# Two-layer trunk: attention, convolution, recurrence, product-key experts and gated projection

A Trainium2 kernel in Tile, and a series of changes to it. Each change is traced through the code, then its result is given.

The kernel keeps the residual `h` in SBUF for 256 tokens and runs `layer` twice: three mixing branches, a product-key expert block, then a gated projection. Weights stream in through `load` on the sync queue, and `split` cuts each 1024-column half into `hi` and `lo` tiles, which `mm3` multiplies in three matmuls per product. In the expert block `route`, `soften` and `turn` pick the experts and their gates, `hot` builds one-hot tiles, and `place` multiplies them into a gate matrix that is staged in SBUF and stored to the DRAM tile `gd`. `u_pass` runs 64 times, and `v_pass`, which trails it by `RUN_AHEAD` passes, reads the gates back and accumulates into four `acc` banks. The tile framework derives every semaphore from the tile accesses and hands out each tag's slots at first write.

## The inputs

The reference program's inputs, by name, type and shape:

~~~text
x: float32 [1, 256, 1024]
p: float32 [2, 1, 256, 256]
norm_mix: float32 [2, 1024]
w_in: float32 [2, 1024, 9728]
attn_sinks: float32 [2, 16]
conv_w: float32 [2, 3, 1024]
rec_conv_w: float32 [2, 4, 1024]
rec_conv_b: float32 [2, 1024]
w_rgate: float32 [2, 4, 256, 256]
b_rgate: float32 [2, 1024]
w_igate: float32 [2, 4, 256, 256]
b_igate: float32 [2, 1024]
lru_lambda: float32 [2, 1024]
w_branch: float32 [2, 3, 1024, 1024]
w_out: float32 [2, 1024, 1024]
norm_ffn: float32 [2, 1024]
w_peer_q: float32 [2, 1024, 2048]
peer_sub_keys: float32 [2, 2, 128, 128]
peer_u: float32 [2, 16384, 1024]
peer_v: float32 [2, 16384, 1024]
norm_ple: float32 [2, 1024]
w_ple_gate: float32 [2, 1024, 1024]
w_ple_proj: float32 [2, 256, 1024]
norm_final: float32 [1024]
~~~

## The kernel

This version passes the check below.

~~~python
from contextlib import ExitStack
import concourse.bass as bass
import concourse.tile as tile
from concourse import mybir
from concourse._compat import with_exitstack
F32 = mybir.dt.float32
F32R = mybir.dt.float32r
F16 = mybir.dt.float16
I32 = mybir.dt.int32
U32 = mybir.dt.uint32
AF = mybir.ActivationFunctionType
OP = mybir.AluOpType
AX = mybir.AxisListType
PSUM = bass.MemoryType.PSUM
DRAM = bass.MemoryType.DRAM
P = 128
T = 256
KT = 8
NL = 2
HEADS = 8
TOPK = 16
NPAIR = 64
G_START = 9
RUN_AHEAD = 27
TG = 8
GPAD = 16
SG = 16
AHEAD = 200
GS = 2.0 ** 15
EPS = 1e-6
NEG = -1e30
PERM = [0, 4, 1, 5, 2, 6, 3, 7, 8, 12, 9, 13, 10, 14, 11, 15]
ROW_LEN = [16 // (i + 1) for i in range(16)]
ROW_START = [sum(ROW_LEN[:i]) for i in range(16)]
NCAND = sum(ROW_LEN)
C_Q, C_K, C_V = 0, 1024, 1280
C_CB, C_CC, C_CX, C_RX, C_RY, C_G = 1536, 2560, 3584, 4608, 5632, 6656
V_MIX, V_FFN, V_PLE = 0, 8, 16
V_CONV, V_RCONV, V_RB = 24, 48, 80
V_BR, V_BI, V_LAM, V_SINK = 88, 96, 104, 112
V_LAYER = 128
V_FINAL = NL * V_LAYER
V_START = V_FINAL + 8
V_KEYS = V_START + 16
V_ALL = V_KEYS + NL * 256
def plan():
    out = []
    def cols(name, c0, n):
        for c in range(n):
            for k in range(KT):
                out.append((name, k * P, c0 + c * P))
    cols("w_in", C_K, 2)
    cols("q", 0, 8)
    for k in range(KT):
        for m in range(2):
            out.append(("w_in", k * P, C_V + m * P))
    for j in range(0, KT, 2):
        cols("w_in", C_CX + j * P, 2)
        cols("w_in", C_CC + j * P, 2)
        cols("w_in", C_CB + j * P, 2)
    for j in range(0, KT, 2):
        cols("w_in", C_RX + j * P, 2)
        cols("w_in", C_RY + j * P, 2)
    for n in range(3):
        for j in range(0, KT, 2):
            cols("w_in", C_G + n * 1024 + j * P, 2)
            if n == 0:
                for name in ("w_rgate", "w_igate"):
                    for jo in range(2):
                        for ki in range(2):
                            out.append((name, (j // 2, ki * P), jo * P))
            cols("b%d" % n, j * P, 2)
    cols("w_out", 0, 8)
    cols("w_peer_q", 0, 16)
    for c in range(8):
        for k in range(2):
            out.append(("w_ple_proj", k * P, c * P))
    cols("w_ple_gate", 0, 8)
    return out
@with_exitstack
def trunk_kernel(ctx: ExitStack, tc: tile.TileContext, xT, pT, vecs, wmix, wu, wv, outT, dbg=None, layers=NL):
    nc = tc.nc
    pool = lambda name, bufs, **kw: ctx.enter_context(tc.tile_pool(name=name, bufs=bufs, **kw))
    cst = pool("cst", 1)
    raws = pool("raws", 3)
    parts = pool("parts", 3)
    xp = pool("xp", 4)
    act = pool("act", 7)
    big = pool("big", 3)
    work = pool("work", 2)
    small = pool("small", 2)
    psum = pool("psum", 2, space=PSUM)
    dram = pool("dram", 2, space=DRAM)
    def acc_bank(name, shape=(P, 2, T)):
        return psum.tile(list(shape), F32, name=name, tag="acc", bufs=4)
    def mm_bank(name, shape=(P, 2, T)):
        return psum.tile(list(shape), F32, name=name, tag="mm", bufs=2)
    def aux_bank(name, shape=(P, 2, T)):
        return psum.tile(list(shape), F32, name=name, tag="aux", bufs=2)
    h = cst.tile([P, KT, T], F32, name="h")
    vec = cst.tile([P, V_ALL], F32, name="vec")
    first = raws.tile([P, 2048], F32, name="first", tag="raw")
    with tc.high_priority(offset=100000):
        nc.scalar.dma_start(vec[:, :V_KEYS], vecs[:, :V_KEYS])
        nc.sync.dma_start(h[:, 0:2, :], xT[:, 0:2, :])
        nc.sync.dma_start(first[:, 0:512], wmix[0, 0, :, 0:512])
        nc.sync.dma_start(h[:, 2:4, :], xT[:, 2:4, :])
        nc.sync.dma_start(first[:, 512:1024], wmix[0, 0, :, 512:1024])
        nc.sync.dma_start(h[:, 4:8, :], xT[:, 4:8, :])
        nc.sync.dma_start(first[:, 1024:], wmix[0, 0, :, 1024:])
    nc.scalar.dma_start(vec[:, V_KEYS:], vecs[:, V_KEYS:])
    ones = cst.tile([P, P], F32, name="ones")
    nc.gpsimd.memset(ones, 1.0)
    ident = cst.tile([P, P], F32, name="ident")
    nc.gpsimd.affine_select(ident, ones, pattern=[[-1, P]], compare_op=OP.is_equal, fill=0.0, base=0, channel_multiplier=1)
    mask = cst.tile([P, 2, P], F32, name="mask")
    nc.gpsimd.memset(mask, 0.0)
    nc.gpsimd.affine_select(mask[:, 0, :], mask[:, 0, :], pattern=[[1, P]], compare_op=OP.is_gt, fill=NEG, base=0, channel_multiplier=-1)
    nc.gpsimd.affine_select(mask[:, 1, :], mask[:, 1, :], pattern=[[-1, P]], compare_op=OP.is_ge, fill=NEG, base=0, channel_multiplier=1)
    iota_i = cst.tile([P, P, TG], F16, name="iota_i")
    nc.gpsimd.iota(iota_i, pattern=[[1, P], [0, TG]], base=0, channel_multiplier=0, allow_small_or_imprecise_dtypes=True)
    iota_k = cst.tile([P, TOPK], F32, name="iota_k")
    nc.gpsimd.iota(iota_k, pattern=[[1, TOPK]], base=0, channel_multiplier=0, allow_small_or_imprecise_dtypes=True)
    eps = cst.tile([P, 1], F32, name="eps")
    nc.gpsimd.memset(eps, EPS)
    count = [0]
    pool_share = [(0, 1)]
    def split(src, name, cuts=1):
        with tc.high_priority(offset=AHEAD):
            hi = parts.tile([P, 1024], F32R, name=name + "h", tag="hi")
            lo = parts.tile([P, 1024], F32R, name=name + "l", tag="lo")
            a, b = pool_share[0]
            count[0] += 1
            eng = nc.gpsimd if count[0] * a // b != (count[0] - 1) * a // b else nc.vector
            for c in range(cuts):
                s = slice(c * 1024 // cuts, (c + 1) * 1024 // cuts)
                nc.scalar.copy(hi[:, s], src[:, s])
                eng.tensor_sub(lo[:, s], src[:, s], hi[:, s].bitcast(F32))
        return hi, lo
    def load(src, name):
        with tc.high_priority(offset=AHEAD):
            raw = raws.tile([P, 2048], F32, name=name, tag="raw")
            nc.sync.dma_start(raw, src)
        return raw
    class Stream:
        def __init__(self, l):
            self.l, self.n, self.raw, self.cur = l, 0, None, None
        def next(self, w=1):
            if self.n % 16 == 0:
                self.raw = load(wmix[self.l, self.n // 16], "w%d_%d" % (self.l, self.n // 16)) if self.l or self.n else first
            if self.n % 8 == 0:
                o = self.n % 16 * P
                self.cur = split(self.raw[:, o : o + 1024], "w%d_%d" % (self.l, self.n // 8), 1 if self.l or self.n else 2)
            o = self.n % 8 * P
            self.n += w
            return self.cur[0][:, o : o + w * P], self.cur[1][:, o : o + w * P]
    def mm3(out, w, xh, xl, start, stop, **kw):
        nc.tensor.matmul(out, w[0], xh, start=start, stop=False, **kw)
        nc.tensor.matmul(out, w[0], xl, start=False, stop=False, **kw)
        nc.tensor.matmul(out, w[1], xh, start=False, stop=stop, **kw)
    def pair(st, x, name, bank=mm_bank, k=KT):
        ps = bank(name)
        for c in range(2):
            for kt in range(k):
                mm3(ps[:, c, :], st.next(), x[0][:, kt, :], x[1][:, kt, :], kt == 0, kt == k - 1)
        return ps
    def new_x(name):
        return [xp.tile([P, KT, T], F32R, name=name + s, tag="x") for s in "hl"]
    def sumsq(j, sq, name):
        if j == 0:
            nc.scalar.activation(sq, h[:, 0:2, :], AF.Square)
        else:
            t = work.tile([P, 2, T], F32, name=name + "s%d" % j, tag="w2b")
            nc.scalar.activation(t, h[:, j : j + 2, :], AF.Square)
            nc.vector.tensor_add(sq, sq, t)
    def rms(sq, name):
        ps = aux_bank(name + "ps")
        for c in range(2):
            nc.tensor.matmul(ps[:, 0, :], ones, sq[:, c, :], start=c == 0, stop=c == 1)
        rstd = small.tile([P, T], F32, name=name + "r", tag="rstd")
        nc.scalar.activation(rstd, ps[:, 0, :], AF.Sqrt, bias=eps, scale=1.0 / 1024)
        nc.vector.reciprocal(rstd, rstd)
        return rstd
    def norm(g0, name):
        xg = new_x(name + "g")
        sq = work.tile([P, 2, T], F32, name=name + "sq", tag="w2a")
        for k in range(KT):
            g = vec[:, g0 + k : g0 + k + 1]
            nc.scalar.activation(xg[0][:, k, :], h[:, k, :], AF.Copy, scale=g)
            nc.vector.scalar_tensor_tensor(xg[1][:, k, :], h[:, k, :], g, xg[0][:, k, :].bitcast(F32), op0=OP.mult, op1=OP.subtract)
        for k in range(0, KT, 2):
            sumsq(k, sq, name)
        return xg, rms(sq, name)
    def scaled(g0, rstd, name, ks=range(KT), xs=None):
        xs = xs or new_x(name + "s")
        for k in ks:
            g = vec[:, g0 + k : g0 + k + 1]
            t = work.tile([P, T], F32, name=name + "t%d" % k, tag="w2a")
            nc.vector.scalar_tensor_tensor(t, h[:, k, :], g, rstd, op0=OP.mult, op1=OP.mult)
            nc.scalar.copy(xs[0][:, k, :], t)
            nc.vector.tensor_sub(xs[1][:, k, :], t, xs[0][:, k, :].bitcast(F32))
        return xs
    sp4 = cst.tile([P, NL, KT], F32, name="sp4")
    def decay_rates():
        lam = cst.tile([P, NL, KT], F32, name="lam")
        for l in range(NL):
            nc.vector.tensor_copy(lam[:, l, :], vec[:, l * V_LAYER + V_LAM : l * V_LAYER + V_LAM + KT])
        ex = cst.tile([P, NL, KT], F32, name="ex")
        tt = cst.tile([P, NL, KT], F32, name="tt")
        nc.vector.tensor_scalar(ex, lam, -1.0, None, op0=OP.mult)
        nc.vector.tensor_tensor(ex, ex, lam, op=OP.min)
        nc.scalar.activation(ex, ex, AF.Exp)
        nc.vector.tensor_scalar(tt, ex, 2.0, None, op0=OP.add)
        nc.vector.reciprocal(tt, tt)
        nc.vector.tensor_mul(ex, ex, tt)
        s2 = cst.tile([P, NL, KT], F32, name="s2")
        nc.vector.tensor_mul(s2, ex, ex)
        nc.vector.tensor_scalar(tt, s2, 1.0 / 17, 1.0 / 15, op0=OP.mult, op1=OP.add)
        for n in (13, 11, 9, 7, 5, 3, 1):
            nc.vector.tensor_mul(tt, tt, s2)
            nc.vector.tensor_scalar(tt, tt, 1.0 / n, None, op0=OP.add)
        nc.vector.tensor_mul(tt, tt, ex)
        nc.vector.tensor_scalar(sp4, lam, -1.0, 0.0, op0=OP.mult, op1=OP.max)
        nc.vector.scalar_tensor_tensor(sp4, tt, 2.0, sp4, op0=OP.mult, op1=OP.add)
        nc.vector.tensor_scalar(sp4, sp4, -4.0, None, op0=OP.mult)
    def rb(rstd):
        return rstd[:, None, :].to_broadcast([P, 2, T])
    def store(dst, src, n=2):
        nc.scalar.copy(dst[0], src)
        nc.vector.tensor_sub(dst[1], src, dst[0].bitcast(F32))
    def new_big(name, dt=F32, shape=(P, KT, T)):
        return big.tile(list(shape), dt, name=name, tag="big")
    def new_act(name, dt=F32, shape=(P, KT, T)):
        return act.tile(list(shape), dt, name=name, tag="act")
    def t2(name, shape, dt=F32):
        return work.tile(list(shape), dt, name=name, tag="t2", bufs=3)
    def dump(name, ap):
        if dbg and name in dbg:
            nc.sync.dma_start(dbg[name], ap)
    def layer(l):
        V = l * V_LAYER
        st = Stream(l)
        L = "L%d" % l
        pool_share[0] = (0, 1)
        x1g, r1 = norm(V + V_MIX, L + "n1")
        kT = work.tile([P, 2, T], F32, name=L + "kT", tag="wph")
        ps = pair(st, x1g, L + "k")
        nc.vector.tensor_mul(kT, ps, rb(r1))
        qT = new_big(L + "qT")
        for j in range(0, KT, 2):
            ps = pair(st, x1g, L + "q%d" % j)
            nc.vector.tensor_mul(qT[:, j : j + 2, :], ps, rb(r1))
        x1 = scaled(V + V_MIX, r1, L + "n1")
        ps = mm_bank(L + "v", (P, 2, 256))
        for kt in range(KT):
            w = st.next(2)
            for b in range(2):
                s = slice(b * P, (b + 1) * P)
                first, last = kt == 0 and b == 0, kt == KT - 1
                nc.tensor.matmul(ps[:, b, :], x1[0][:, kt, s], w[0], start=first, stop=False, skip_group_check=True)
                nc.tensor.matmul(ps[:, b, :], x1[0][:, kt, s], w[1], start=False, stop=False, skip_group_check=True)
                nc.tensor.matmul(ps[:, b, :], x1[1][:, kt, s], w[0], start=False, stop=last, skip_group_check=True)
        vt = work.tile([P, 2, 256], F32, name=L + "vt", tag="wpl")
        nc.scalar.copy(vt, ps)
        attn = [new_act(L + "at" + s, F32R) for s in "hl"]
        for b in range(2):
            nk = b + 1
            for kt in range(2):
                es, dgs = [], []
                ee = xp.tile([P, 2, 4, nk * P], F32, name=L + "e%d%d" % (b, kt), tag="x")
                for kv in (2 * kt, 2 * kt + 1):
                    n = L + "a%d%d" % (b, kv)
                    r0 = kv % 2 * 64
                    e = ee[:, kv % 2]
                    mx = small.tile([P, 4], F32, name=n + "m", tag="mx", bufs=4)
                    den = small.tile([P, 4], F32, name=n + "d", tag="den", bufs=4)
                    sk = small.tile([P, 4], F32, name=n + "s", tag="sk", bufs=4)
                    sinks = vec[:, V + V_SINK + 8 * kt : V + V_SINK + 8 * kt + 8].rearrange("p (g two) -> p g two", two=2)[:, :, kv % 2]
                    for half in range(nk):
                        sc = aux_bank(n + "sc%d" % half, (P, 4 // nk, nk * P))
                        for gg in range(4 // nk):
                            g = half * 2 + gg
                            nc.tensor.matmul(
                                sc[:, gg, :], qT[r0 : r0 + 64, 4 * kt + g, b * P : (b + 1) * P],
                                kT[r0 : r0 + 64, kt, 0 : nk * P], start=True, stop=True)
                        for gg in range(4 // nk):
                            g = half * 2 + gg
                            nc.vector.tensor_tensor_reduce(
                                e[:, g, :], sc[:, gg, :], mask.rearrange("p a k -> p (a k)")[:, (2 - nk) * P :],
                                0.125, sinks[:, g : g + 1], OP.add, OP.max, mx[:, g : g + 1])
                    nc.vector.tensor_sub(sk, sinks, mx)
                    nc.vector.tensor_scalar(mx, mx, -1.0, None, op0=OP.mult)
                    for g in range(4):
                        nc.scalar.activation(e[:, g, :], e[:, g, :], AF.Exp, bias=mx[:, g : g + 1], accum_out=den[:, g : g + 1])
                    nc.scalar.activation(sk, sk, AF.Exp)
                    nc.vector.tensor_add(den, den, sk)
                    nc.vector.reciprocal(den, den)
                    dg = t2(n + "dg", (P, 4, P))
                    for g in range(4):
                        nc.vector.tensor_scalar(dg[:, g, :], ident, den[:, g : g + 1], None, op0=OP.mult)
                    es.append(e)
                    dgs.append(dg)
                po = acc_bank(L + "ao%d%d" % (b, kt), (P, 4, P))
                for kv in range(2):
                    e, dg = es[kv], dgs[kv]
                    for kb in range(nk):
                        pt = acc_bank(L + "at%d%d%d%d" % (b, kt, kv, kb), (P, 4, P))
                        for g in range(4):
                            nc.tensor.matmul(pt[:, g, :], e[:, g, kb * P : (kb + 1) * P], dg[:, g, :], start=True, stop=True)
                        et = t2(L + "et%d%d%d%d" % (b, kt, kv, kb), (P, 4, P))
                        nc.scalar.copy(et, pt)
                        nc.tensor.matmul(
                            po[kv * 64 : kv * 64 + 64, :, :], vt[:, kb, (2 * kt + kv) * 64 : (2 * kt + kv) * 64 + 64], et,
                            start=kb == 0, stop=kb == nk - 1, skip_group_check=True)
                s = slice(b * P, (b + 1) * P)
                store([a[:, 4 * kt : 4 * kt + 4, s] for a in attn], po)
        conv = [new_act(L + "cv" + s, F32R) for s in "hl"]
        for j in range(0, KT, 2):
            ps = pair(st, x1, L + "cx%d" % j)
            cx = work.tile([P, 2, T], F32, name=L + "cxs%d" % j, tag="w2a")
            nc.scalar.copy(cx, ps)
            pc = work.tile([P, 2, T + 2], F32, name=L + "pc%d" % j, tag="pc", bufs=1)
            nc.gpsimd.memset(pc[:, :, 0:2], 0.0)
            ps = pair(st, x1, L + "cc%d" % j)
            nc.vector.tensor_mul(pc[:, :, 2:], ps, cx)
            y = work.tile([P, 2, T], F32, name=L + "cy%d" % j, tag="w2b")
            for c in range(2):
                w = [vec[:, V + V_CONV + i * KT + j + c : V + V_CONV + i * KT + j + c + 1] for i in range(3)]
                nc.vector.tensor_scalar(y[:, c, :], pc[:, c, 2 : 2 + T], w[2], None, op0=OP.mult)
                for i in (1, 0):
                    nc.vector.scalar_tensor_tensor(y[:, c, :], pc[:, c, i : i + T], w[i], y[:, c, :], op0=OP.mult, op1=OP.add)
            ps = pair(st, x1, L + "cb%d" % j)
            nc.vector.tensor_mul(y, ps, y)
            store([a[:, j : j + 2, :] for a in conv], y)
        if l == 0:
            decay_rates()
        xr = new_act(L + "xr")
        xrp = new_x(L + "xr")
        gy = new_big(L + "gy")
        for j in range(0, KT, 2):
            ps = pair(st, x1, L + "rx%d" % j)
            pr = work.tile([P, 2, T + 3], F32, name=L + "pr%d" % j, tag="pc", bufs=1)
            nc.gpsimd.memset(pr[:, :, 0:3], 0.0)
            nc.scalar.copy(pr[:, :, 3:], ps)
            for c in range(2):
                w = [vec[:, V + V_RCONV + i * KT + j + c : V + V_RCONV + i * KT + j + c + 1] for i in range(4)]
                o = xr[:, j + c, :]
                nc.scalar.activation(o, pr[:, c, 3 : 3 + T], AF.Identity, scale=w[3], bias=vec[:, V + V_RB + j + c : V + V_RB + j + c + 1])
                for i in (2, 1, 0):
                    nc.vector.scalar_tensor_tensor(o, pr[:, c, i : i + T], w[i], o, op0=OP.mult, op1=OP.add)
            store([a[:, j : j + 2, :] for a in xrp], xr[:, j : j + 2, :])
            ps = pair(st, x1, L + "ry%d" % j)
            nc.scalar.activation(gy[:, j : j + 2, :], ps, AF.Gelu_apprx_tanh)
        rg = new_act(L + "rg")
        ig = new_big(L + "ig")
        def rec_gates(hd):
            for gate, bias in ((rg, V_BR), (ig, V_BI)):
                ps = aux_bank(L + "g%d%d" % (hd, bias))
                for jo in range(2):
                    for ki in range(2):
                        mm3(ps[:, jo, :], st.next(), xrp[0][:, 2 * hd + ki, :], xrp[1][:, 2 * hd + ki, :], ki == 0, ki == 1)
                for jo in range(2):
                    j = 2 * hd + jo
                    nc.scalar.activation(gate[:, j, :], ps[:, jo, :], AF.Sigmoid, bias=vec[:, V + bias + j : V + bias + j + 1])
        rc = new_big(L + "rc")
        def rec_decay():
            for j in range(KT):
                nc.scalar.activation(rg[:, j, :], rg[:, j, :], AF.Tanh, scale=sp4[:, l, j : j + 1])
            nc.scalar.activation(rc, rg, AF.Sqrt, scale=-4.0)
        def recur(j):
            s = slice(j, j + 2)
            u = work.tile([P, 2, T], F32, name=L + "ru%d" % j, tag="w2b")
            nc.vector.tensor_scalar(u, rg[:, s], -1.0, 1.0, op0=OP.mult, op1=OP.add)
            for c in range(2):
                nc.vector.reciprocal(u[:, c, :], u[:, c, :])
            nc.gpsimd.tensor_mul(ig[:, s], ig[:, s], xr[:, s])
            nc.gpsimd.tensor_mul(rc[:, s], rc[:, s], ig[:, s])
            nc.vector.tensor_mul(rc[:, s], rc[:, s], u)
            nc.vector.scalar_tensor_tensor(rg[:, s], rg[:, s], 1.0, u, op0=OP.add, op1=OP.mult)
            nc.vector.memset(rg[:, s, 0:1], 0.0)
            f = lambda a: a.rearrange("p k t -> p (k t)")
            nc.vector.tensor_tensor_scan(f(ig[:, s]), f(rg[:, s]), f(rc[:, s]), 0.0, op0=OP.mult, op1=OP.add)
            nc.vector.tensor_mul(gy[:, s], gy[:, s], ig[:, s])
            store([a[:, s] for a in xrp], gy[:, s])
        rec = xrp
        merged = new_act(L + "mg")
        mgp = [new_act(L + "m" + s, F32R) for s in "hl"]
        for n, branch in enumerate((attn, conv, rec)):
            for j in range(0, KT, 2):
                ps = pair(st, x1, L + "mg%d%d" % (n, j))
                g = work.tile([P, 2, T], F32, name=L + "gt%d%d" % (n, j), tag="w2a")
                nc.scalar.activation(g, ps, AF.Sigmoid)
                if n == 0:
                    rec_gates(j // 2)
                ps = pair(st, branch, L + "y%d%d" % (n, j))
                m = merged[:, j : j + 2, :]
                if n == 0:
                    nc.vector.tensor_mul(m, ps, g)
                else:
                    nc.vector.tensor_mul(g, ps, g)
                    nc.vector.tensor_add(m, m, g)
                if n == 1:
                    recur(j)
                if n == 2:
                    store([a[:, j : j + 2, :] for a in mgp], m)
            if n == 0:
                rec_decay()
                pool_share[0] = (0, 1)
            if n == 1:
                pool_share[0] = (0, 1)
        for j in range(0, KT, 2):
            ps = pair(st, mgp, L + "o%d" % j)
            nc.vector.tensor_add(h[:, j : j + 2, :], h[:, j : j + 2, :], ps)
        dump("h1_%d" % l, h)
        pool_share[0] = (1, 1)
        x2g, r2 = norm(V + V_FFN, L + "n2")
        keys = vec[:, V_KEYS + l * 256 : V_KEYS + l * 256 + 256].rearrange("p (a n) -> p a n", a=2)
        tops = work.tile([P, 2, HEADS, 2, TOPK], F32, name=L + "ts", tag="wph")
        topi = work.tile([P, 2, HEADS, 2, TOPK], U32, name=L + "ti", tag="wpl")
        def scores(hd, q):
            sp = aux_bank(L + "sc%d" % hd, (P, 2, 2, P))
            for b in range(2):
                for a in range(2):
                    nc.tensor.matmul(sp[:, b, a, :], q[:, a, b * P : (b + 1) * P], keys[:, a, :], start=True, stop=True)
            sc = work.tile([P, 2, 2, P], F32, name=L + "scs%d" % hd, tag="w2b")
            nc.scalar.copy(sc, sp)
            for b in range(2):
                for a in range(2):
                    s, v, ix = sc[:, b, a, :], tops[:, b, hd, a, :], topi[:, b, hd, a, :]
                    nc.vector.max(v[:, 0:8], s)
                    nc.vector.max_index(ix[:, 0:8], v[:, 0:8], s)
                    nc.vector.match_replace(s, v[:, 0:8], s, -3e38)
                    nc.vector.max(v[:, 8:16], s)
                    nc.vector.max_index(ix[:, 8:16], v[:, 8:16], s)
        last = x2 = None
        for hd in range(HEADS):
            ps = pair(st, x2g, L + "pq%d" % hd)
            q = work.tile([P, 2, T], F32, name=L + "pqs%d" % hd, tag="w2a")
            with tc.high_priority(offset=AHEAD):
                nc.vector.tensor_mul(q, ps, rb(r2))
            if last:
                scores(*last)
            last = (hd, q)
            if 2 <= hd < 6:
                x2 = scaled(V + V_FFN, r2, L + "n2", (2 * hd - 4, 2 * hd - 3), x2)
        gd = dram.tile([T // SG, P, P + GPAD, SG], F32, name=L + "gd", tag="gd")
        routed = []
        starts = vec[:, V_START : V_START + 16]
        def route(b):
            n = L + "r%d" % b
            sm = lambda name, shape=(P, HEADS, TOPK), dt=F32, tag=None: small.tile(list(shape), dt, name=n + name, tag="r" + (tag or name), bufs=1)
            cand = work.tile([P, HEADS, NCAND], F32, name=n + "cand", tag="wph")
            s1, s2_ = tops[:, b, :, 0, :], tops[:, b, :, 1, :]
            for i in range(8):
                w = ROW_LEN[i]
                nc.vector.tensor_add(
                    cand[:, :, ROW_START[i] : ROW_START[i] + w], s1[:, :, i : i + 1].to_broadcast([P, HEADS, w]), s2_[:, :, 0:w])
            nc.vector.tensor_add(cand[:, :, ROW_START[8] : NCAND], s1[:, :, 8:16], s2_[:, :, 0:1].to_broadcast([P, HEADS, 8]))
            best = sm("best")
            pos = sm("pos", dt=U32)
            for hd in range(HEADS):
                s, v, ix = cand[:, hd, :], best[:, hd, :], pos[:, hd, :]
                nc.vector.max(v[:, 0:8], s)
                nc.vector.max_index(ix[:, 0:8], v[:, 0:8], s)
                nc.vector.match_replace(s, v[:, 0:8], s, -3e38)
                nc.vector.max(v[:, 8:16], s)
                nc.vector.max_index(ix[:, 8:16], v[:, 8:16], s)
            posf = sm("posf")
            nc.vector.tensor_copy(posf, pos)
            tp = work.tile([P, 2, HEADS, 2, TOPK], F32, name=n + "tp", tag="wpl")
            ti, pay = tp[:, 0], tp[:, 1]
            nc.vector.tensor_copy(ti, topi[:, b])
            nc.vector.tensor_copy(pay[:, :, :, 0:1], ti[:, :, :, 0:1])
            nc.vector.tensor_sub(pay[:, :, :, 1:], ti[:, :, :, 1:], ti[:, :, :, :-1])
            dst = sm("dst", (P, TOPK))
            nc.vector.memset(dst[:, 0:1], 0.0)
            nc.vector.tensor_sub(dst[:, 1:], starts[:, 1:], starts[:, :-1])
            nc.vector.scalar_tensor_tensor(
                pay[:, :, 0, :], dst[:, None, :].to_broadcast([P, HEADS, TOPK]), 1024.0, pay[:, :, 0, :], op0=OP.mult, op1=OP.add)
            S4 = [P, HEADS, TOPK, TOPK]
            hit = new_big(n + "hit", shape=S4)
            nc.vector.tensor_tensor(hit, posf[:, :, :, None].to_broadcast(S4), starts[:, None, None, :].to_broadcast(S4), op=OP.is_ge)
            nc.vector.tensor_mul(hit, hit, pay[:, :, 0, :][:, :, None, :].to_broadcast(S4))
            code = sm("code")
            nc.vector.tensor_reduce(code, hit, axis=AX.X, op=OP.add)
            ci = sm("ci", dt=I32, tag="pos")
            nc.vector.tensor_copy(ci, code)
            si = sm("si", dt=I32, tag="code")
            nc.vector.tensor_single_scalar(si, ci, 10, op=OP.logical_shift_right)
            nc.vector.tensor_single_scalar(ci, ci, 1023, op=OP.bitwise_and)
            e1 = sm("e1")
            nc.vector.tensor_copy(e1, ci)
            sf = sm("sf")
            nc.vector.tensor_copy(sf, si)
            nc.vector.tensor_sub(sf, posf, sf)
            nc.vector.tensor_tensor(hit, sf[:, :, :, None].to_broadcast(S4), iota_k[:, None, None, :].to_broadcast(S4), op=OP.is_ge)
            nc.vector.tensor_mul(hit, hit, pay[:, :, 1, :][:, :, None, :].to_broadcast(S4))
            e2 = sm("e2")
            nc.vector.tensor_reduce(e2, hit, axis=AX.X, op=OP.add)
            return e1, e2, best
        def soften(b):
            n = L + "r%d" % b
            e1, e2, best = chosen[b]
            gt = small.tile([P, HEADS, TOPK], F32, name=n + "gt", tag="rsf", bufs=1)
            nc.vector.tensor_sub(gt, best, best[:, :, 0:1].to_broadcast([P, HEADS, TOPK]))
            nc.scalar.activation(gt, gt, AF.Exp)
            gs = small.tile([P, HEADS], F32, name=n + "gs", tag="rgs", bufs=1)
            nc.vector.tensor_reduce(gs, gt, axis=AX.X, op=OP.add)
            nc.vector.reciprocal(gs, gs)
            nc.vector.tensor_mul(gt, gt, gs[:, :, None].to_broadcast([P, HEADS, TOPK]))
            chosen[b] = (e1, e2, gt)
        def turn(b):
            n = L + "r%d" % b
            pt = aux_bank(n + "pt", (P, 3, P))
            for i, a in enumerate(chosen[b]):
                nc.tensor.transpose(pt[:, i, :], a.rearrange("p h k -> p (h k)"), ident)
            eT = small.tile([P, 2, P], F16, name=n + "eT", tag="eT", bufs=2)
            nc.vector.tensor_copy(eT, pt[:, 0:2, :])
            g2 = small.tile([P, 2, P], F16, name=n + "g2", tag="g2", bufs=2)
            rest = small.tile([P, P], F32, name=n + "rest", tag="rcode", bufs=1)
            nc.vector.tensor_scalar(rest, pt[:, 2, :], GS, None, op0=OP.mult)
            nc.vector.tensor_copy(g2[:, 0], rest)
            nc.vector.tensor_sub(g2[:, 1], rest, g2[:, 0])
            routed.append((eT, g2))
        def hot(tg):
            eT, g2 = routed[tg // (P // TG)]
            m = L + "t%d" % tg
            o = tg % (P // TG) * TG
            S4 = [P, 2, P, TG]
            bc = lambda a: a[:, :, None, o : o + TG].to_broadcast(S4)
            og = xp.tile([P, 4, P, TG], F16, name=m + "og", tag="x")
            nc.vector.tensor_tensor(og[:, 0:2], iota_i[:, None].to_broadcast(S4), bc(eT), op=OP.is_equal)
            nc.vector.tensor_mul(og[:, 2:4], og[:, 0:1].to_broadcast(S4), bc(g2))
            return og
        stage = [None]
        def place(tg, og):
            m = L + "t%d" % tg
            if tg * TG % SG == 0:
                stage[0] = new_big(m + "st", shape=(P, P, SG))
            for t4 in range(0, TG, 4):
                pg = aux_bank(m + "pg%d" % t4, (P, 4, P))
                for t in range(4):
                    for i in range(2):
                        nc.tensor.matmul(pg[:, t, :], og[:, 1, :, t4 + t], og[:, 2 + i, :, t4 + t], start=i == 0, stop=i == 1)
                to = tg * TG % SG + t4
                nc.scalar.activation(stage[0][:, :, to : to + 4].rearrange("p i t -> p t i"), pg, AF.Copy, scale=1.0 / GS)
            if (tg + 1) * TG % SG == 0:
                with tc.high_priority(offset=2 * AHEAD):
                    nc.sync.dma_start(gd[tg * TG // SG, :, 0:P, :], stage[0])
        acts = {}
        acc = [acc_bank(L + "acc%d" % i) for i in range(4)]
        gread = [None]
        def u_pass(i, between):
            raw = load(wu[l, i], L + "u%d" % i)
            ps = mm_bank(L + "ua%d" % i)
            if i % 4 == 0:
                acts[i // 4] = new_act(L + "act%d" % i, shape=(P, 8, T))
            for e in range(2):
                w = split(raw[:, e * 1024 : (e + 1) * 1024], L + "u%d%d" % (i, e))
                for kt in range(KT):
                    if (e, kt) in ((0, 4), (1, 4)):
                        between(i, e)
                    s = slice(kt * P, (kt + 1) * P)
                    mm3(ps[:, e, :], (w[0][:, s], w[1][:, s]), x2[0][:, kt, :], x2[1][:, kt, :], kt == 0, kt == KT - 1)
            nc.scalar.activation(acts[i // 4][:, i % 4 * 2 : i % 4 * 2 + 2, :], ps, AF.Gelu_apprx_tanh)
        def v_pass(i):
            if i % 4 == 0:
                g = xp.tile([P, T // SG, 8, SG], F32, name=L + "gr%d" % i, tag="x")
                nc.sync.dma_start(g, gd[:, :, 8 * (i // 4) : 8 * (i // 4) + 8, :].rearrange("g p i t -> p g i t"))
                gread[0] = g
            raw = load(wv[l, i], L + "v%d" % i)
            wt = work.tile([P, 2, T], F32, name=L + "wt%d" % i, tag="w2a")
            o = i % 4 * 2
            for e in range(2):
                nc.vector.tensor_mul(
                    wt[:, e, :].rearrange("p (g t) -> p g t", t=SG), acts[i // 4][:, o + e, :].rearrange("p (g t) -> p g t", t=SG),
                    gread[0][:, :, o + e, :])
            wp = [work.tile([P, 2, T], F32R, name=L + "wp%d%s" % (i, s), tag="wp" + s) for s in "hl"]
            store(wp, wt)
            w = [split(raw[:, e * 1024 : (e + 1) * 1024], L + "v%d%d" % (i, e)) for e in range(2)]
            order = [(e, d) for e in range(2) for d in range(KT)]
            if i == NPAIR - 1:
                order = [(e, d) for d in range(KT) for e in range(2)]
            for e, d in order:
                s = slice(d * P, (d + 1) * P)
                mm3(acc[d // 2][:, d % 2, :], (w[e][0][:, s], w[e][1][:, s]), wp[0][:, e, :], wp[1][:, e, :],
                    i == 0 and e == 0 and d % 2 == 0, i == NPAIR - 1 and e == 1, skip_group_check=True)
        chosen = []
        groups = list(range(T // TG))
        hots = []
        def matrix(i, e):
            if i == 0 and e == 1:
                scores(*last)
                chosen.append(route(0))
            if i < G_START:
                return
            if len(hots) > 1 or (hots and not groups):
                place(*hots.pop(0))
            if groups:
                hots.append((groups[0], hot(groups.pop(0))))
        for i in range(NPAIR + RUN_AHEAD):
            if i == 12:
                pool_share[0] = (0, 1)
            if i == G_START - 3:
                soften(0)
            if i == G_START + 3:
                soften(1)
            if i == G_START - 2:
                turn(0)
                chosen.append(route(1))
            if i == G_START + 4:
                turn(1)
            if i < NPAIR:
                u_pass(i, matrix)
            if i >= RUN_AHEAD:
                assert i > RUN_AHEAD or not hots and not groups
                v_pass(i - RUN_AHEAD)
        for i in range(4):
            nc.vector.tensor_add(h[:, 2 * i : 2 * i + 2, :], h[:, 2 * i : 2 * i + 2, :], acc[i])
        dump("h2_%d" % l, h)
        pt = work.tile([P, 2, T], F32, name=L + "p", tag="w2b")
        nc.sync.dma_start(pt, pT[l])
        pp = [work.tile([P, 2, T], F32R, name=L + "pp" + s, tag="wp" + s) for s in "hl"]
        store(pp, pt)
        proj = new_big(L + "proj")
        for j in range(0, KT, 2):
            ps = pair(st, pp, L + "pj%d" % j, k=2)
            nc.scalar.copy(proj[:, j : j + 2, :], ps)
        x3g, r3 = norm(V + V_PLE, L + "n3")
        for j in range(0, KT, 2):
            ps = pair(st, x3g, L + "pg%d" % j)
            g = work.tile([P, 2, T], F32, name=L + "pgs%d" % j, tag="w2a")
            nc.vector.tensor_mul(g, ps, rb(r3))
            nc.scalar.activation(g, g, AF.Sigmoid)
            nc.vector.tensor_mul(g, g, proj[:, j : j + 2, :])
            nc.vector.tensor_add(h[:, j : j + 2, :], h[:, j : j + 2, :], g)
        dump("h3_%d" % l, h)
    for l in range(layers):
        layer(l)
    sq = work.tile([P, 2, T], F32, name="fsq", tag="w2a")
    for j in range(0, KT, 2):
        sumsq(j, sq, "f")
    rstd = rms(sq, "f")
    o = new_big("fo")
    for k in range(KT):
        nc.vector.scalar_tensor_tensor(o[:, k, :], h[:, k, :], vec[:, V_FINAL + k : V_FINAL + k + 1], rstd, op0=OP.mult, op1=OP.mult)
        if k % 2:
            nc.sync.dma_start(outT[:, k - 1 : k + 1, :], o[:, k - 1 : k + 1, :])
def lay_out(inputs):
    import numpy as np
    a = {k: np.asarray(v) for k, v in inputs.items()}
    f = np.float32
    heads = a["w_in"][:, :, :1024].reshape(NL, 1024, 16, 64)[:, :, PERM].reshape(NL, 1024, 1024)
    battn = a["w_branch"][:, 0].reshape(NL, 16, 64, 1024)[:, PERM].reshape(NL, 1024, 1024)
    mats = {"w_in": a["w_in"], "q": heads, "b0": battn, "b1": a["w_branch"][:, 1], "b2": a["w_branch"][:, 2]}
    order = plan()
    n = len(order) // 16
    wmix = np.empty((NL, n, P, 16, P), f)
    for i, (name, r, c) in enumerate(order):
        m = mats.get(name, a.get(name))
        if isinstance(r, tuple):
            m, r = m[:, r[0]], r[1]
        wmix[:, i // 16, :, i % 16, :] = m[:, r : r + P, c : c + P]
    wu = np.ascontiguousarray(a["peer_u"].reshape(NL, NPAIR, 2, P, KT, P).transpose(0, 1, 5, 2, 4, 3)).reshape(NL, NPAIR, P, 2048)
    wv = np.ascontiguousarray(a["peer_v"].reshape(NL, NPAIR, 2, P, 1024).transpose(0, 1, 3, 2, 4)).reshape(NL, NPAIR, P, 2048)
    vecs = np.empty((P, V_ALL), f)
    def put(c, x):
        x = x.reshape(-1, P).T
        vecs[:, c : c + x.shape[1]] = x
    for l in range(NL):
        V = l * V_LAYER
        for c, name in ((V_MIX, "norm_mix"), (V_FFN, "norm_ffn"), (V_PLE, "norm_ple"), (V_CONV, "conv_w"), (V_RCONV, "rec_conv_w"),
                        (V_RB, "rec_conv_b"), (V_BR, "b_rgate"), (V_BI, "b_igate"), (V_LAM, "lru_lambda")):
            put(V + c, a[name][l])
        vecs[:, V + V_SINK : V + V_SINK + 16] = a["attn_sinks"][l][PERM]
        vecs[:, V_KEYS + l * 256 : V_KEYS + l * 256 + 256] = a["peer_sub_keys"][l].transpose(2, 0, 1).reshape(P, 256)
    put(V_FINAL, a["norm_final"])
    vecs[:, V_START : V_START + 16] = np.array(ROW_START, f)
    xT = np.ascontiguousarray(a["x"].reshape(T, KT, P).transpose(2, 1, 0))
    pT = np.ascontiguousarray(a["p"].reshape(NL, T, 2, P).transpose(0, 3, 2, 1))
    return {"xT": xT, "pT": pT, "vecs": vecs, "wmix": wmix.reshape(NL, n, P, 2048), "wu": wu, "wv": wv}
def kernel(**inputs):
    import numpy as np
    import concourse.bacc as bacc
    from concourse.bass_utils import run_bass_kernel_spmd
    nc = bacc.Bacc("TRN2", target_bir_lowering=False, num_devices=1)
    arrays = lay_out(inputs)
    args = [nc.dram_tensor(k, v.shape, F32, kind="ExternalInput").ap() for k, v in arrays.items()]
    args.append(nc.dram_tensor("outT", (P, KT, T), F32, kind="ExternalOutput").ap())
    with tile.TileContext(nc) as tc:
        trunk_kernel(tc, *args)
    r = run_bass_kernel_spmd(nc, [arrays], core_ids=[0])
    out = np.asarray(r.results[0]["outT"])
    return np.ascontiguousarray(out.transpose(2, 1, 0)).reshape(1, T, 1024)
~~~

## The check

Each version is built for the chip and then run in the instruction-level simulator with its race detector on. The run must end, and the outputs must be finite and agree with the reference within bounds. A version can fail by a data race (a PSUM bank conflict among them), a semaphore race, a deadlock, NaN or inf, wrong values, a read of memory that it has not written, or a refusal by the build. The simulator fills memory that was never written with NaN and refuses most reads of bytes that still belong to an earlier tile. Tile gives a tile its slot at its first write; tiles of one tag take their slots in the order in which the code first writes them, while other ready work may be reordered; a deadlock over slots is found when the kernel is built.

## Change 1, to the kernel above

~~~diff
--- before.py
+++ after.py
@@ -233,7 +233,7 @@
     def new_act(name, dt=F32, shape=(P, KT, T)):
         return act.tile(list(shape), dt, name=name, tag="act")
     def t2(name, shape, dt=F32):
-        return work.tile(list(shape), dt, name=name, tag="t2", bufs=3)
+        return work.tile(list(shape), dt, name=name, tag="t2", bufs=2)
     def dump(name, ap):
         if dbg and name in dbg:
             nc.sync.dma_start(dbg[name], ap)
~~~

The change lowers `bufs` from 3 to 2 for the tag `t2`, which holds the `dg` and `et` tiles of the attention block. Two things are to be checked: whether a `t2` slot can come free for each `et` when both `dg` tiles are already written, and whether the first-write order of `pt` and `po` in tag `acc` lets the last read of a `dg` precede that `et`.

For each `b` and `kt` the code first writes two tiles by `dg = t2(n + "dg", (P, 4, P))`, one per `kv`, which fill both slots of tag `t2`. A `dg` is read only by the four matmuls into each `pt`, once per `kb` in `range(nk)`. At `b` = 0, `nk` is 1: one `pt` ends the reads of the first `dg`, and `et` takes its slot. At `b` = 1, `nk` is 2, so after the `pt` of `kb` = 0 the first `dg` still has four reads to come.

Tag `acc` is first written in code order: `pt` of `kb` = 0, then `po`, then `pt` of `kb` = 1. `po` is requested earlier, but its first write is the matmul that reads `et` of `kb` = 0.

The circle closes at `b` = 1, `kt` = 0. `nc.scalar.copy(et, pt)` waits for a `t2` slot. The first `dg` holds one until `pt` of `kb` = 1 is written, that `pt` waits behind `po`, and `po` waits for `et`. The second `dg` is read only by the still later `pt` tiles of `kv` = 1. Neither slot comes free, and the build stops in a deadlock.

Verdict: it deadlocks.

Result: the version deadlocked.

~~~text
DeadlockException: Deadlock detected!
Tile L0r1dst_5480 (needed by I-5481, InstMemset from kernel.py::476) is waiting for a slot of tag 'rdst' of pool 'small' (bufs=1); all of that tag's slots are held by L0r0dst_5007.
Tile L0et1000_753 (needed by I-754, InstTensorCopy from kernel.py::311) is waiting for a slot of tag 't2' of pool 'work' (bufs=2); all of that tag's slots are held by L0a10dg_715, L0a11dg_742.
Tile L0xrh_1675 (needed by I-1748, InstTensorCopy from kernel.py::229) is waiting for a slot of tag 'x' of pool 'xp' (bufs=4); all of that tag's slots are held by L0e10_692, L0e11_782, L0n1sh_451, L0n1sl_452.
Tile L1pc2_15296 (needed by I-15297, InstMemset from kernel.py::323) is waiting for a slot of tag 'pc' of pool 'work' (bufs=1); all of that tag's slots are held by L1pc0_15104.
[cut]
~~~

## Change 2, to the kernel above

~~~diff
--- before.py
+++ after.py
@@ -20,8 +20,8 @@
 HEADS = 8
 TOPK = 16
 NPAIR = 64
-G_START = 9
-RUN_AHEAD = 27
+G_START = 10
+RUN_AHEAD = 24
 TG = 8
 GPAD = 16
 SG = 16
@@ -124,7 +124,7 @@
     eps = cst.tile([P, 1], F32, name="eps")
     nc.gpsimd.memset(eps, EPS)
     count = [0]
-    pool_share = [(0, 1)]
+    pool_share = [(1, 4)]
     def split(src, name, cuts=1):
         with tc.high_priority(offset=AHEAD):
             hi = parts.tile([P, 1024], F32R, name=name + "h", tag="hi")
@@ -241,7 +241,7 @@
         V = l * V_LAYER
         st = Stream(l)
         L = "L%d" % l
-        pool_share[0] = (0, 1)
+        pool_share[0] = (1, 4)
         x1g, r1 = norm(V + V_MIX, L + "n1")
         kT = work.tile([P, 2, T], F32, name=L + "kT", tag="wph")
         ps = pair(st, x1g, L + "k")
@@ -407,7 +407,7 @@
                 rec_decay()
                 pool_share[0] = (0, 1)
             if n == 1:
-                pool_share[0] = (0, 1)
+                pool_share[0] = (1, 4)
         for j in range(0, KT, 2):
             ps = pair(st, mgp, L + "o%d" % j)
             nc.vector.tensor_add(h[:, j : j + 2, :], h[:, j : j + 2, :], ps)
@@ -526,11 +526,13 @@
             eT, g2 = routed[tg // (P // TG)]
             m = L + "t%d" % tg
             o = tg % (P // TG) * TG
-            S4 = [P, 2, P, TG]
-            bc = lambda a: a[:, :, None, o : o + TG].to_broadcast(S4)
-            og = xp.tile([P, 4, P, TG], F16, name=m + "og", tag="x")
-            nc.vector.tensor_tensor(og[:, 0:2], iota_i[:, None].to_broadcast(S4), bc(eT), op=OP.is_equal)
-            nc.vector.tensor_mul(og[:, 2:4], og[:, 0:1].to_broadcast(S4), bc(g2))
+            bc = lambda a: a[:, None, o : o + TG].to_broadcast([P, P, TG])
+            o1 = t2(m + "o1", (P, P, TG), F16)
+            og = xp.tile([P, 3, P, TG], F16, name=m + "og", tag="x")
+            nc.vector.tensor_tensor(o1, iota_i, bc(eT[:, 0, :]), op=OP.is_equal)
+            nc.vector.tensor_tensor(og[:, 2], iota_i, bc(eT[:, 1, :]), op=OP.is_equal)
+            for i in range(2):
+                nc.vector.tensor_mul(og[:, i], o1, bc(g2[:, i]))
             return og
         stage = [None]
         def place(tg, og):
@@ -541,12 +543,11 @@
                 pg = aux_bank(m + "pg%d" % t4, (P, 4, P))
                 for t in range(4):
                     for i in range(2):
-                        nc.tensor.matmul(pg[:, t, :], og[:, 1, :, t4 + t], og[:, 2 + i, :, t4 + t], start=i == 0, stop=i == 1)
+                        nc.tensor.matmul(pg[:, t, :], og[:, 2, :, t4 + t], og[:, i, :, t4 + t], start=i == 0, stop=i == 1)
                 to = tg * TG % SG + t4
                 nc.scalar.activation(stage[0][:, :, to : to + 4].rearrange("p i t -> p t i"), pg, AF.Copy, scale=1.0 / GS)
             if (tg + 1) * TG % SG == 0:
-                with tc.high_priority(offset=2 * AHEAD):
-                    nc.sync.dma_start(gd[tg * TG // SG, :, 0:P, :], stage[0])
+                nc.sync.dma_start(gd[tg * TG // SG, :, 0:P, :], stage[0])
         acts = {}
         acc = [acc_bank(L + "acc%d" % i) for i in range(4)]
         gread = [None]
@@ -558,7 +559,7 @@
             for e in range(2):
                 w = split(raw[:, e * 1024 : (e + 1) * 1024], L + "u%d%d" % (i, e))
                 for kt in range(KT):
-                    if (e, kt) in ((0, 4), (1, 4)):
+                    if (e, kt) in ((0, 2), (0, 7), (1, 4)):
                         between(i, e)
                     s = slice(kt * P, (kt + 1) * P)
                     mm3(ps[:, e, :], (w[0][:, s], w[1][:, s]), x2[0][:, kt, :], x2[1][:, kt, :], kt == 0, kt == KT - 1)
@@ -599,8 +600,8 @@
             if groups:
                 hots.append((groups[0], hot(groups.pop(0))))
         for i in range(NPAIR + RUN_AHEAD):
-            if i == 12:
-                pool_share[0] = (0, 1)
+            if i == RUN_AHEAD:
+                pool_share[0] = (1, 4)
             if i == G_START - 3:
                 soften(0)
             if i == G_START + 3:
~~~

The change retimes the routing, gives GpSimd some `split` work, rebuilds `og` with three planes and a `t2` tile `o1`, and drops the raised priority of the `gd` store. Two things are to be checked: whether `hot` and `place` agree on every plane of `og`, and whether all `groups` pass through `turn`, `hot` and `place` in time for the `gd` reads of `v_pass`.

`hot` writes the one-hot of `eT[:, 0, :]` into `o1`, that of `eT[:, 1, :]` into `og[:, 2]`, and `o1` times `g2[:, i]` into `og[:, i]` for `i` = 0 and 1. `place` takes `og[:, 2, :, t4 + t]` as stationary and `og[:, i, :, t4 + t]` as moving operand, so rows of `pg` are second indices, columns first indices, and both gate parts are summed. `o1` needs 128 · 8 · 2 = 2,048 bytes, as a `dg` does, and its slot is free after two multiplies.

From pass 10 `between` comes three times a pass. `turn(1)` runs at pass 14, and group 16, the first to read `routed[1]`, is built in pass 15. Group 31 is built in pass 20, and `place`, two calls behind, ends in pass 21. `v_pass(0)` follows at pass 24, so the assert holds. The 16 stores cover all 16 rows of `gd`, and the read into `g` depends on each, whatever its priority.

`e` is 1 once in pass 0, so `route(0)` runs once. A `lo` written by GpSimd lies in SBUF, and `mm3` waits for it.

Verdict: it passes the check.

Result: the version passed the check.

## Change 3, on top of change 2

~~~diff
--- before.py
+++ after.py
@@ -600,8 +600,8 @@
             if groups:
                 hots.append((groups[0], hot(groups.pop(0))))
         for i in range(NPAIR + RUN_AHEAD):
-            if i == RUN_AHEAD:
-                pool_share[0] = (1, 4)
+            if i == 12:
+                pool_share[0] = (0, 1)
             if i == G_START - 3:
                 soften(0)
             if i == G_START + 3:
~~~

The change sets `pool_share[0]` to `(0, 1)` at pass 12, where the version before set `(1, 4)` at pass `RUN_AHEAD`. Two things are to be checked: whether each `lo` slot passing from a GpSimd writer to a VectorE writer waits for its earlier readers, and whether the `gd` stores at ordinary priority still free `stage` slots without a circular wait through `load`, `split` and `place`.

In passes 0 to 11 the share is `(1, 1)`, so the 24 `split` calls of `u_pass` use `nc.gpsimd`. From pass 12, `count[0] * a // b` is 0 on both sides and every later `split` of the layer uses `nc.vector`. Tag `lo` has three slots, and each `lo` of a pass is read by the third matmul of eight `mm3` calls. A slot is released after all its accessors, so the VectorE write waits for those eight matmuls, and they had waited for the GpSimd write. The handover thus goes through TensorE completions, whichever engine wrote before. Both engines subtract the same `hi` from the same `src`.

A `stage` tile is one of three `big` slots and is freed by its store into `gd`. That store waits for four activations, each of which reads a `pg` filled by eight matmuls from `og`. An `og` waits for an `x` slot, and from group 2 on the `place` of an earlier group frees it.

No link of this chain takes a `raw`, `hi` or `lo` slot, so raised `load` and `split` work may run first but cannot be waited on in a circle. All groups are placed by pass 21, before `v_pass(0)` at pass 24.

Verdict: it passes the check.

Result: the version passed the check.

## Change 4, on top of change 2

~~~diff
--- before.py
+++ after.py
@@ -547,7 +547,8 @@
                 to = tg * TG % SG + t4
                 nc.scalar.activation(stage[0][:, :, to : to + 4].rearrange("p i t -> p t i"), pg, AF.Copy, scale=1.0 / GS)
             if (tg + 1) * TG % SG == 0:
-                nc.sync.dma_start(gd[tg * TG // SG, :, 0:P, :], stage[0])
+                with tc.high_priority(offset=2 * AHEAD):
+                    nc.sync.dma_start(gd[tg * TG // SG, :, 0:P, :], stage[0])
         acts = {}
         acc = [acc_bank(L + "acc%d" % i) for i in range(4)]
         gread = [None]
~~~

The change puts the store of `stage[0]` into `gd` inside `tc.high_priority(offset=2 * AHEAD)`. Two things are to be checked: whether the store still waits for every activation that fills its `stage` tile, and whether moving it ahead of the `load` transfers on the sync queue leaves an order in which the `raw`, `big` and `x` slots all come free.

`stage[0]` covers `SG` = 16 tokens, and each activation in `place` fills four of them, so four activations over two groups write one tile. The store is traced after the fourth and reads the whole tile, which makes it depend on all four. `tc.high_priority` changes which ready instruction is chosen; it removes no dependence, so the store still follows its four writers.

On the sync queue the store can now pass a later `load`. Its own needs are four `pg` tiles, the two `og` tiles behind them, and the `u_pass` matmuls that precede them on TensorE. Each of those matmuls is issued after the `load` that it depends on, so no such `load` has to come after the store. A later `load` that is passed waits for the store to be issued and for one of three `raw` slots, which the two `split` calls of an earlier tile free.

The store frees its `big` slot on completion, earlier or no later than the next use: three slots serve 16 `stage` tiles in turn. The `x` slots of `og` are freed by the matmuls of `place`, with no store involved. After the last `place` in pass 21, `g` takes a free `x` slot and waits for all 16 stores.

Verdict: it passes the check.

Result: the version passed the check.

## Change 5, to the kernel above

~~~diff
--- before.py
+++ after.py
@@ -541,7 +541,7 @@
                 pg = aux_bank(m + "pg%d" % t4, (P, 4, P))
                 for t in range(4):
                     for i in range(2):
-                        nc.tensor.matmul(pg[:, t, :], og[:, 1, :, t4 + t], og[:, 2 + i, :, t4 + t], start=i == 0, stop=i == 1)
+                        nc.tensor.matmul(pg[:, t, :], og[:, 2, :, t4 + t], og[:, i, :, t4 + t], start=i == 0, stop=i == 1)
                 to = tg * TG % SG + t4
                 nc.scalar.activation(stage[0][:, :, to : to + 4].rearrange("p i t -> p t i"), pg, AF.Copy, scale=1.0 / GS)
             if (tg + 1) * TG % SG == 0:
~~~

The change makes the matmul in `place` take `og[:, 2]` as its stationary operand and `og[:, i]` as its moving operand, leaving `hot` as it is. Two things are to be checked: whether plane 2 of `og`, as `hot` writes it, holds the one-hot of the second expert index, and whether planes 0 and 1 hold the two gate-weighted parts whose sum belongs in `pg`.

`hot` writes `og[:, 0:2]` by comparing `iota_i` with `bc(eT)`, so plane 0 is the one-hot of the first index and plane 1 that of the second. It then writes `og[:, 2:4]` as `og[:, 0:1]` times `bc(g2)`: planes 2 and 3 are the first index's one-hot, weighted by the two gate parts. Plane 2, which `place` now loads as stationary operand, therefore holds a weighted first index. It does not hold the second.

The Trainium skill's page "TensorE: Matmul & The Clock Gate" gives a matmul as `lhsT.T @ rhs`. With moving planes 0 and 1, a pair (e1, e2) adds the high gate part at row e1, column e1, and again at row e1, column e2. The entry owed is the sum of both parts at row e2, column e1. Plane 3, the low part, is never read.

`lay_out` puts expert e1 · 128 + e2 at partition e2 of column e1, and `v_pass` multiplies `acts` by `gread[0]` in that layout. Every pair with e1 different from e2 thus weights two other experts. Shapes, slots and waits are unchanged, so the run ends with finite but wrong values.

Verdict: it gives wrong values.

Result: the version gave wrong values.

~~~text
output 0 (1, 256, 1024): relative error 1.086e+00 (under 2e-2 is asked for); farthest at (0, 140, 599): -3.756608009338379 for 11.076064109802246
~~~

## Change 6, to the kernel above

~~~diff
--- before.py
+++ after.py
@@ -501,7 +501,7 @@
         def soften(b):
             n = L + "r%d" % b
             e1, e2, best = chosen[b]
-            gt = small.tile([P, HEADS, TOPK], F32, name=n + "gt", tag="rsf", bufs=1)
+            gt = small.tile([P, HEADS, TOPK], F32, name=n + "gt", tag="rsf", bufs=2)
             nc.vector.tensor_sub(gt, best, best[:, :, 0:1].to_broadcast([P, HEADS, TOPK]))
             nc.scalar.activation(gt, gt, AF.Exp)
             gs = small.tile([P, HEADS], F32, name=n + "gs", tag="rgs", bufs=1)
~~~

The change raises `bufs` from 1 to 2 on the `gt` tile that `soften` takes under tag `rsf`. Two things are to be checked: whether tag `rsf` may carry two buffers here while `sf` in `route` requests it with `bufs=1`, and whether `gt` keeps its slot until `turn` has transposed it, with `route(1)` writing another `sf`.

`route` requests its tile by `sf = sm("sf")`, and `sm` forms the tag as `"r" + (tag or name)`, which is `rsf`, in pool `small` with `bufs=1`. `soften` requests `gt` from the same pool under `tag="rsf"`, now with `bufs=2`. Tiles of one tag in one pool share one set of slots, so the slot count belongs to the tag and both requests have to name the same number. `route(0)` is called from `matrix` inside `u_pass(0)` and enters the tag with 1. `soften(0)`, at pass `G_START - 3` = 6, names 2.

For the lifetimes, `gt` of `soften(0)` is read last by the third `nc.tensor.transpose` of `turn(0)` at pass 7. `chosen.append(route(1))` stands after `turn(0)` there, so the next `sf` is first written after that `gt` in code order.

Those lifetimes are in order, but they never come into play. The two numbers clash at the `small.tile` call in `soften(0)`, while the kernel is being traced and before any slot is handed out, and the build refuses it.

Verdict: the build refuses it.

Result: the version was refused by the build.

~~~text
AssertionError: In a pool, same tags must have the same bufs, align_bytes and offset, but bufs 2 != 1 or align_bytes 32 != 32 or offset None != None for rsf
  line 691, in kernel: trunk_kernel(tc, *args)
  line 639, in trunk_kernel: layer(l)
  line 605, in layer: soften(0)
  line 504, in soften: gt = small.tile([P, HEADS, TOPK], F32, name=n + "gt", tag="rsf", bufs=2)
~~~

## Change 7, to the kernel above

~~~diff
--- before.py
+++ after.py
@@ -545,8 +545,7 @@
                 to = tg * TG % SG + t4
                 nc.scalar.activation(stage[0][:, :, to : to + 4].rearrange("p i t -> p t i"), pg, AF.Copy, scale=1.0 / GS)
             if (tg + 1) * TG % SG == 0:
-                with tc.high_priority(offset=2 * AHEAD):
-                    nc.sync.dma_start(gd[tg * TG // SG, :, 0:P, :], stage[0])
+                nc.sync.dma_start(gd[tg * TG // SG, :, 0:P, :], stage[0])
         acts = {}
         acc = [acc_bank(L + "acc%d" % i) for i in range(4)]
         gread = [None]
~~~

The change takes the store of `stage[0]` into `gd` out of its `tc.high_priority` block, so that it runs at ordinary priority. Two things are to be checked: whether each `stage` slot of tag `big` can still be released without a circular wait through the prioritised `load` and `split` work, and whether every `gd` store is complete before `v_pass` reads its rows into `g`.

A `stage` tile takes one of three `big` slots and gives it back when its store into `gd` is complete. The store needs four activations, each needs a `pg` bank with eight matmuls, and those need an `og`, whose `x` slot an earlier `place` frees from group 2 on. No `raw`, `hi` or `lo` slot occurs in that chain. In the other direction, `load` and `split` wait for `mm3` matmuls, and these for `ps` banks drained into `acts`. Seven `act` slots of four passes each carry passes 0 to 27 without the release of an `acts` tile. Work preferred over a store therefore never waits for that store in a circle; a ready store stays ready until it is picked.

From pass 9 `between` comes twice a pass: group 31 is built in pass 24 and placed in pass 25, and `v_pass(0)` comes at pass 27. The 16 stores and the read into `g` share the sync queue, and the Trainium skill's page "DMA: Bandwidth & Descriptors" says a queue does not order a read behind an earlier write. The order comes from the accesses to `gd`: the read spans all 16 rows, so it waits for the completion of all 16 stores.

Verdict: it passes the check.

Result: the version passed the check.
